# A change to a kernel

A Trainium2 kernel in raw Bass. Each change is traced through the code before it is run; then its result is given, and at the end why.

## The inputs

From the reference program:

~~~python
D_MODEL = 2048
BATCH = 1
SEQ = 512
DEPTH = 1
DEC_BATCH = 8
DEC_SEQ = 8
PAST_LEN = 2048
PAGE_SIZE = 128
N_HEADS = 8
QK_NOPE_DIM = 128
QK_ROPE_DIM = 64
V_HEAD_DIM = 128
Q_RANK = 512
KV_RANK = 256
MLA_WIDTH = N_HEADS * V_HEAD_DIM
MLA_SCALE = (QK_NOPE_DIM + QK_ROPE_DIM) ** -0.5
ROPE_THETA = 10000.0
Q_BLOCK = 128
POOL_GROUPS = 4
POOL_WINDOWS = (2, 4, 8, 16)
POOL_GROUP_DIM = 128
POOL_WIDTH = POOL_GROUPS * POOL_GROUP_DIM
POOL_STATE_LEN = 15
MEM_TOKENS = 256
MEM_HEADS = 4
MEM_HEAD_DIM = 128
MEM_WIDTH = MEM_HEADS * MEM_HEAD_DIM
D_MIX = MLA_WIDTH + POOL_WIDTH + MEM_WIDTH
D_IN = Q_RANK + KV_RANK + QK_ROPE_DIM + POOL_WIDTH + MEM_WIDTH + D_MIX
SPLIT_POINTS = (Q_RANK, Q_RANK + KV_RANK, Q_RANK + KV_RANK + QK_ROPE_DIM,
                Q_RANK + KV_RANK + QK_ROPE_DIM + POOL_WIDTH,
                Q_RANK + KV_RANK + QK_ROPE_DIM + POOL_WIDTH + MEM_WIDTH)
RMS_EPS = 1e-6
kernel_name = "hymba_mla_pool_memory_decode_step"
~~~

The reference program's inputs, by name, type and shape:

~~~text
x_prompt: float32 [1, 512, 2048]
x_sample: float32 [8, 8, 2048]
mem_prompt: float32 [1, 256, 2048]
cache_ckv: float32 [1, 160, 128, 256]
cache_krope: float32 [1, 160, 128, 64]
page_table: int32 [8, 16]
state_pool: float32 [1, 8, 15, 512]
cache_mem_k: float32 [1, 8, 256, 4, 128]
cache_mem_v: float32 [1, 8, 256, 4, 128]
attn_norm: float32 [1, 2048]
mem_norm: float32 [1, 2048]
w_in: float32 [1, 2048, 3904]
q_a_norm: float32 [1, 512]
w_q_b: float32 [1, 512, 8, 192]
kv_a_norm: float32 [1, 256]
w_k_b: float32 [1, 256, 8, 128]
w_v_b: float32 [1, 256, 8, 128]
w_pool: float32 [1, 4, 128, 128]
pool_scale: float32 [1, 512]
w_mem_kv: float32 [1, 2048, 1024]
w_out: float32 [1, 2048, 2048]
final_norm: float32 [2048]
~~~

## The kernel

This version passes the check below. Parts that the changes do not touch are left out, as marked.

~~~python
from contextlib import ExitStack
import numpy as np
import concourse.bass as bass
from concourse import mybir
F32 = mybir.dt.float32
F32R = mybir.dt.float32r
I32 = mybir.dt.int32
ALU = mybir.AluOpType
ACT = mybir.ActivationFunctionType
AX = mybir.AxisListType.X
P = 128
D = 2048
SEQ = 512
DB, DS = 8, 8
NS = DB * DS
# ... lines 16 to 19 left out
PAST, PAGE = 2048, 128
NPAGE = PAST // PAGE
NH, NOPE, ROPE, DV = 8, 128, 64, 128
QR, KVR = 512, 256
KV = KVR + ROPE
# ... lines 25 to 41 left out
def f32(ap):
    return ap.bitcast(F32)
# ... lines 44 to 52 left out
    def sem(self, name):
        one = self.held.enter_context(self.nc.semaphore(name))
        self.used.append(one)
        return one
# ... lines 57 to 64 left out
def memory_stage(nc, a, s):
    with ExitStack() as ctx:
        sb = lambda n, sh, dt=F32: ctx.enter_context(nc.sbuf_tensor(n, sh, dt))
        sem = s.sem
# ... lines 69 to 78 left out
        ident = sem("m_ident")
        with nc.Block() as block:
# ... lines 81 to 94 left out
            def _(pool):
                pool.memset(s.ident[:], 0.0).then_inc(ident, 1)
                pool.memset(s.ones[:], 1.0).then_inc(ident, 1)
                pool.wait_ge(ident, 2)
                pool.affine_select(out=s.ident[:], in_=s.ident[:], compare_op=ALU.not_equal, fill=1.0,
                                   base=0, pattern=[[-1, P]], channel_multiplier=1).then_inc(ident, 1)
                pool.wait_ge(ident, 3)
# ... lines 102 to 120 left out
            def _(dve):
# ... lines 122 to 127 left out
                for c in range(4):
                    dve.wait_ge(memx[c], 16)
                    dve.wait_ge(hi_done, 4 * c + 4)
                    for k in range(4 * c, 4 * c + 4):
                        dve.scalar_tensor_tensor(out=mlo[:, k, :], in0=mraw[:, k, :], scalar=s.gmem[:, k:k + 1],
                                                 in1=f32(mhi[:, k, :]), op0=ALU.mult, op1=ALU.subtract).then_inc(lo_done, 1)
# ... lines 134 to 176 left out
def split_hi(act, s, u0, u1):
    for u in range(u0, u1):
# ... lines 179 to 182 left out
        act.activation(s.whi[:, u % SPL, 0:w], s.wraw[:, u % RAW, 0:w], ACT.Copy).then_inc(s.w_hi, 1)
def split_lo(dve, s, u0, u1):
    for u in range(u0, u1):
# ... lines 186 to 189 left out
        dve.tensor_tensor(s.wlo[:, u % SPL, 0:w], s.wraw[:, u % RAW, 0:w], f32(s.whi[:, u % SPL, 0:w]),
                          ALU.subtract).then_inc(s.w_lo, 1)
# ... lines 192 to 196 left out
def projection_stage(nc, a, s):
    with ExitStack() as ctx:
        sb = lambda n, sh, dt=F32: ctx.enter_context(nc.sbuf_tensor(n, sh, dt))
        sem = s.sem
# ... lines 201 to 229 left out
        kv_z, kv_sq, kv_n, rope, prep = sem("p_kvz"), sem("p_kvsq"), sem("p_kvn"), sem("p_rope"), sem("p_prep")
# ... lines 231 to 239 left out
        with nc.Block() as block:
            @block.sync
            def _(sp):
# ... lines 243 to 253 left out
                sp.wait_ge(rope, 6)
# ... lines 255 to 269 left out
            def _(pool):
# ... lines 271 to 281 left out
                pool.tensor_tensor(t[0], k1, cos[:], ALU.mult).then_inc(rope, 1)
                pool.tensor_tensor(t[1], k2, sin[:], ALU.mult).then_inc(rope, 1)
                pool.tensor_tensor(t[2], k1, sin[:], ALU.mult).then_inc(rope, 1)
                pool.tensor_tensor(t[3], k2, cos[:], ALU.mult).then_inc(rope, 1)
                pool.wait_ge(rope, 4)
                pool.tensor_tensor(k1, t[0], t[1], ALU.subtract).then_inc(rope, 1)
                pool.tensor_tensor(k2, t[2], t[3], ALU.add).then_inc(rope, 1)
# ... lines 289 to 322 left out
            def _(act):
# ... lines 324 to 342 left out
                act.activation(wph[:], wpr[:], ACT.Copy).then_inc(wp_hi, 1)
# ... lines 344 to 355 left out
                for j in range(FEATS):
                    u = BASE + 2 * j + 2
                    split_hi(act, s, min(u, UNITS), min(u + 2, UNITS))
                    if j == 9:
                        act.wait_ge(tail, 1)
                        act.activation(xnat[0:STATE, 0, 0:GR * P], k4[0:STATE, 2, :], ACT.Copy).then_inc(tail_sb, 1)
                        act.activation(xnat[0:NS, 1, 0:GR * P], k4[0:NS, 3, :], ACT.Copy).then_inc(tail_sb, 1)
# ... lines 363 to 370 left out
            def _(dve):
# ... lines 372 to 376 left out
                for c in range(4):
                    dve.wait_ge(x_hi, 4 * c + 4)
                    for k in range(4 * c, 4 * c + 4):
                        dve.scalar_tensor_tensor(out=xlo[:, k, :], in0=s.mix[:, k, :], scalar=gx[:, k:k + 1],
                                                 in1=f32(xhi[:, k, :]), op0=ALU.mult, op1=ALU.subtract).then_inc(x_lo, 1)
# ... lines 382 to 387 left out
                dve.tensor_tensor(wpl[:], wpr[:], f32(wph[:]), ALU.subtract).then_inc(wp_lo, 1)
# ... lines 389 to 401 left out
                dve.wait_ge(rope, 6)
                for i in range(TT):
                    dve.tensor_scalar(gt[:, P * i:P * i + P], s.ident[:], rx[:, 3, i:i + 1], None, ALU.mult).then_inc(diag, 1)
# ... lines 405 to 408 left out
                for j in range(FEATS):
# ... lines 410 to 434 left out
                    if 0 <= g < GR:
# ... lines 436 to 439 left out
                        dve.scalar_tensor_tensor(out=gt[:, 0:SEQ], in0=sm[:, UPAD:UPAD + SEQ], scalar=1.0 / GW[g],
                                                 in1=U[:, g, UPAD:UPAD + SEQ], op0=ALU.mult, op1=ALU.subtract).then_inc(chain, 1)
# ... lines 442 to 448 left out
                        dve.tensor_tensor(dlo[:], gt[:, 0:T], f32(dhi[:]), ALU.subtract).then_inc(diff, 1)
# ... lines 450 to 521 left out
def query_stage(nc, a, s):
    with ExitStack() as ctx:
        sb = lambda n, sh, dt=F32: ctx.enter_context(nc.sbuf_tensor(n, sh, dt))
        sem = s.sem
        wqn, wqr = sb("wqn", [P, 4, NH * NOPE]), sb("wqr", [P, 4, NH * ROPE])
        wkt = sb("wkt", [P, NH, KVR])
# ... lines 528 to 531 left out
        qrt = sb("qr_tok", [NS, NH, 2 * ROPE])
        rt = sb("rope_tmp", [NS, 4, NH * 32])
        ps = lambda n, sh: ctx.enter_context(nc.psum_tensor(n, sh, F32))
        p_sum, p_qn, p_lat, p_rope, p_qrt, p_kt = (ps("p_sum", [P, 2, 512]), ps("p_qn", [P, 512]), ps("p_lat", [P, 2, 512]),
                                                   ps("p_rope", [NS, 512]), ps("p_qrt", [P, 512]), ps("p_kt", [P, 512]))
# ... lines 537 to 540 left out
        kt_ps, kt_sb, vs_done = sem("q_ktp"), sem("q_kts"), sem("q_vs")
# ... lines 542 to 545 left out
        with nc.Block() as block:
# ... lines 547 to 553 left out
            def _(act):
# ... lines 555 to 557 left out
                act.activation(s.vs_hi[:], s.kvn[0:NS, 4, 0:KVR], ACT.Copy).then_inc(vs_done, 1)
                act.wait_ge(lat_ps, 1)
                for c in range(2):
                    act.activation(hl(s.ql[:, :, c, :], 0), by_seq(p_lat[:, c, :]), ACT.Copy).then_inc(lat_hi, 1)
                act.wait_ge(qrt_ps, 1)
                act.activation(hl(s.qrs[:], 0), by_seq(p_qrt[:]), ACT.Copy).then_inc(qrt_hi, 1)
                act.wait_ge(qrt_hi, 1)
            @block.vector
            def _(dve):
# ... lines 567 to 581 left out
                dve.tensor_tensor(s.vs_lo[:], s.kvn[0:NS, 4, 0:KVR], f32(s.vs_hi[:]), ALU.subtract).then_inc(vs_done, 1)
                dve.wait_ge(kt_ps, 1)
                dve.tensor_copy(s.ckt_s[:], p_kt[:, 0:2 * NS]).then_inc(kt_sb, 1)
                dve.tensor_copy(s.krt_s[:], p_kt[0:ROPE, 2 * NS:3 * NS]).then_inc(kt_sb, 1)
# ... lines 586 to 590 left out
                for c in range(2):
                    dve.wait_ge(lat_hi, c + 1)
                    dve.tensor_tensor(hl(s.ql[:, :, c, :], 1), by_seq(p_lat[:, c, :]), f32(hl(s.ql[:, :, c, :], 0)),
                                      ALU.subtract).then_inc(lat_lo, 1)
                dve.wait_ge(qrt_hi, 1)
                dve.tensor_tensor(hl(s.qrs[:], 1), by_seq(p_qrt[:]), f32(hl(s.qrs[:], 0)), ALU.subtract).then_inc(qrt_lo, 1)
# ... lines 597 to 599 left out
            def _(pe):
                for c in range(2):
                    pe.transpose(p_kt[:, NS * c:NS * c + NS], s.kvn[0:NS, 4, P * c:P * c + P], s.ident[0:NS, 0:NS])
                pe.transpose(p_kt[0:ROPE, 2 * NS:3 * NS], s.kvn[0:NS, 4, KVR:KV], s.ident[0:NS, 0:NS]).then_inc(kt_ps, 1)
# ... lines 604 to 628 left out
                for h in range(NH):
                    last = pe.transpose(p_qrt[:, NS * h:NS * h + NS], qrt[:, h, :], s.ident[0:NS, 0:NS])
                last.then_inc(qrt_ps, 1)
def rope_heads(dve, link, q, cos, sin, tmp, out, heads, roped):
    q1, q2 = q[:, :, 0:32], q[:, :, 32:64]
    c, sn = over_heads(cos, heads), over_heads(sin, heads)
    link(dve.tensor_tensor(tmp[0], q1, c, ALU.mult))
    link(dve.tensor_tensor(tmp[1], q2, sn, ALU.mult))
    link(dve.tensor_tensor(tmp[2], q1, sn, ALU.mult))
    link(dve.tensor_tensor(tmp[3], q2, c, ALU.mult))
    for o in (0, ROPE):
# ... lines 640 to 652 stand in the diff
        low = sb("s_low", [NS, 2, 512])
        sc = sb("scores", [NS, 2, KEYS])
# ... lines 655 to 677 stand in the diff
                sp.dma_start(pages[:], a["page_table"]).then_inc(pg_in, 16)
                sp.dma_start(msk[:], a["new_mask"]).then_inc(misc_in, 16)
# ... lines 680 to 709 stand in the diff
                    if n + 1 < QUADS:
                        keys_hi(n + 1)
                    if n < QUADS:
                        act.wait_ge(sc_ps, n + 1)
# ... lines 714 to 728 stand in the diff
                        act.wait_ge(nmax, b + 1)
                        act.activation(sc[:, b % 2, :], sc[:, b % 2, :], ACT.Exp, bias=st[:, b % 2, 1:2], scale=SCALE,
                                       accum_out=st[:, b % 2, 2:3]).then_inc(exped, 1)
                    if q == 0 and 2 <= b <= DB + 1:
                        act.wait_ge(pv_half, 2 * (b - 1))
                        act.activation(otmp[:], p_o[NS:2 * NS, 0:KVR], ACT.Copy).then_inc(o_low, 1)
                act.wait_ge(o_low, DB)
            @block.vector
            def _(dve):
                k = [0]
                def link(ins):
                    k[0] += 1
                    ins.then_inc(chain, 1)
                    dve.wait_ge(chain, k[0])
                def keys_lo(n):
# ... lines 744 to 752 stand in the diff
                        m = n - VRING
# ... lines 754 to 759 stand in the diff
                        keys_lo(n + 1)
                    if n < QUADS:
                        dve.wait_ge(sc_low, n + 1)
                        if q == 0 and b >= 2:
                            dve.wait_ge(pb_ps, b - 1)
# ... lines 765 to 783 stand in the diff
                                                      scalar=-3.0e38, op0=ALU.add, op1=ALU.max, accum_out=mx[:, 4:5]))
# ... lines 785 to 792 stand in the diff
                    if q == 0 and 2 <= b <= DB + 1:
                        dve.wait_ge(o_low, b - 1)
                        dve.wait_ge(inv, b - 1)
                        if b >= 3:
                            dve.wait_ge(ot_ps, b - 2)
                        link(dve.tensor_tensor(ol[:], p_o[0:NS, 0:KVR], otmp[:], ALU.add))
                        dve.tensor_scalar(ol[:], ol[:], st[:, b % 2, 3:4], None, ALU.mult).then_inc(o_sb, 1)
# ... lines 800 to 829 stand in the diff
                        for c in range(2):
# ... lines 831 to 854 stand in the diff
                                pe.wait_ge(v_lo, m + 1)
                            pe.matmul(p_o[:, 0:KVR], pt[:, g, :], vh[:, m % VRING, g % 4, :], start=g == 0, stop=False)
                            last = pe.matmul(p_o[:, 0:KVR], pt[:, g, :], vl[:, m % VRING, g % 4, :], start=False, stop=False)
                        if half:
                            pe.matmul(p_o[:, 0:KVR], pt[0:NS, 16, :], s.vs_hi[:], start=False, stop=False)
                            last = pe.matmul(p_o[:, 0:KVR], pt[0:NS, 16, :], s.vs_lo[:], start=False, stop=True)
                        last.then_inc(pv_half, 1)
                    if q == 3 and b < DB:
                        if b:
                            pe.wait_ge(tail_low, b)
                            pe.wait_ge(nmax, b)
                        for c in range(2):
                            pe.matmul(p_m[:, 0:NS], f32(s.ql[:, b, c, :]), s.ckt_s[:, NS * c:NS * c + NS], start=c == 0, stop=False)
                        pe.matmul(p_m[:, 0:NS], f32(s.qrs[0:ROPE, b, :]), s.krt_s[:], start=False, stop=True).then_inc(tail_ps, 1)
                    if q == 0 and 2 <= b <= DB + 1:
                        pe.wait_ge(o_sb, b - 1)
# ... lines 871 to 880 stand in the diff
                        last = pe.matmul(p_s[:, 0, NS * h:NS * h + NS], wvb[:, c, DV * h:DV * h + DV],
                                         olt[:, c, h, :, :].rearrange("p b t -> p (b t)"), start=c == 0, stop=c == 1)
                last.then_inc(vb_ps, 1)
def prompt_operands_stage(nc, a, s):
    with ExitStack() as ctx:
        sb = lambda n, sh, dt=F32: ctx.enter_context(nc.sbuf_tensor(n, sh, dt))
        sem = s.sem
        wqr, wvb = sb("wqr_p", [P, 4, NH * ROPE]), sb("wvb_p", [P, 2, NH * DV])
        cos, sin = sb("cos_p", [P, TT, 32]), sb("sin_p", [P, TT, 32])
        ckt = sb("ckt_p", [P, 2, SEQ])
        qrt, tmp = sb("qr_tok_p", [P, 2, NH, 2 * ROPE]), sb("rope_tmp_p", [P, 4, NH * 32])
        ps = lambda n, sh: ctx.enter_context(nc.psum_tensor(n, sh, F32))
        p_ct, p_kr, p_q, p_v, p_t = ps("pp_ct", [P, 2, 512]), ps("pp_kr", [P, 512]), ps("pp_q", [P, 512]), ps("pp_v", [P, 2, 512]), ps("pp_t", [P, 2, 512])
        w_in, tab = [sem("o_w0"), sem("o_w1")], sem("o_tab")
        ct_ps, ct_sb, hi, lo = sem("o_ct"), sem("o_ctsb"), sem("o_hi"), sem("o_lo")
        v_ps, v_hi, v_lo = sem("o_vps"), sem("o_vhi"), sem("o_vlo")
        q_ps, chain, roped, t_ps, t_hi, t_lo = sem("o_qps"), sem("o_chain"), sem("o_roped"), sem("o_tps"), sem("o_thi"), sem("o_tlo")
        with nc.Block() as block:
            @block.sync
            def _(sp):
                sp.dma_start(wvb[:], a["w_vb"]).then_inc(w_in[0], 16)
# ... lines 902 to 909 left out
            def _(act):
                act.wait_ge(ct_ps, 1)
                act.activation(ckt[:], p_ct[:], ACT.Copy).then_inc(ct_sb, 1)
                act.activation(s.krst[0:ROPE, :], p_kr[0:ROPE, :], ACT.Copy).then_inc(hi, 1)
                act.wait_ge(ct_sb, 1)
                act.activation(s.cth[:], ckt[:], ACT.Copy).then_inc(hi, 1)
                for i in range(4):
                    act.activation(s.qah[:, i, :], s.zq[:, i, 0:SEQ], ACT.Copy).then_inc(hi, 1)
                    for j in range(2):
                        act.wait_ge(v_ps, 2 * i + j + 1)
                        act.activation(values_out(i, j)[0], p_v[:, j, :], ACT.Copy).then_inc(v_hi, 1)
                    act.wait_ge(t_ps, i + 1)
                    act.activation(turned(i, 0), p_t[:].rearrange("p a (h t) -> p (a h) t", t=P), ACT.Copy).then_inc(t_hi, 1)
                act.wait_ge(t_hi, 4)
            @block.vector
            def _(dve):
# ... lines 926 to 931 left out
                dve.tensor_tensor(s.krst[ROPE:2 * ROPE, :], p_kr[0:ROPE, :], f32(s.krst[0:ROPE, :]), ALU.subtract).then_inc(lo, 1)
                dve.wait_ge(hi, 2)
                dve.tensor_tensor(s.ctl[:], ckt[:], f32(s.cth[:]), ALU.subtract).then_inc(lo, 1)
                dve.wait_ge(tab, 32)
                for i in range(4):
                    dve.wait_ge(hi, 3 + i)
                    dve.tensor_tensor(s.qal[:, i, :], s.zq[:, i, 0:SEQ], f32(s.qah[:, i, :]), ALU.subtract).then_inc(lo, 1)
                    for j in range(2):
                        dve.wait_ge(v_hi, 2 * i + j + 1)
                        dve.tensor_tensor(values_out(i, j)[1], p_v[:, j, :], f32(values_out(i, j)[0]), ALU.subtract).then_inc(v_lo, 1)
# ... lines 942 to 948 left out
                    dve.tensor_tensor(turned(i, 1), p_t[:].rearrange("p a (h t) -> p (a h) t", t=P), f32(turned(i, 0)),
                                      ALU.subtract).then_inc(t_lo, 1)
                dve.wait_ge(t_lo, 4)
            @block.tensor
            def _(pe):
                for i in range(4):
                    for c in range(2):
                        pe.transpose(p_ct[:, c, P * i:P * i + P], s.kvn[:, i, P * c:P * c + P], s.ident[:])
                    last = pe.transpose(p_kr[0:ROPE, P * i:P * i + P], s.kvn[:, i, KVR:KV], s.ident[:])
# ... lines 958 to 960 left out
                for i in range(4):
# ... lines 962 to 968 left out
                    for j in range(2):
                        if i:
                            pe.wait_ge(v_lo, 2 * i - 1 + j)
                        for c in range(2):
                            last = pe.matmul(p_v[:, j, :], ckt[:, c, P * i:P * i + P], wvb[:, c, 512 * j:512 * j + 512],
# ... lines 974 to 978 left out
                    for h in range(NH):
                        last = pe.transpose(p_t[:, h // 4, P * (h % 4):P * (h % 4) + P], qrt[:, i % 2, h, :], s.ident[:])
                    last.then_inc(t_ps, 1)
TRI = [P * (i * (i + 1)) // 2 for i in range(5)]
def prompt_stage(nc, a, s):
    with ExitStack() as ctx:
        sb = lambda n, sh, dt=F32: ctx.enter_context(nc.sbuf_tensor(n, sh, dt))
        sem = s.sem
# ... lines 987 to 991 left out
        pth, ptl = sb("pt_hi", [P, 4, SEQ], F32R), sb("pt_lo", [P, 4, SEQ], F32R)
        st = sb("p_stat", [P, 2, 4, 4])
        ps = lambda n, sh: ctx.enter_context(nc.psum_tensor(n, sh, F32))
        p_qk, p_s, p_t, p_o = ps("pa_qk", [P, 2, 512]), ps("pa_s", [P, 2, 512]), ps("pa_t", [P, 2, 512]), ps("pa_o", [P, 512])
# ... lines 996 to 999 left out
        with nc.Block() as block:
# ... lines 1001 to 1024 left out
            def _(act):
                def weights(h):
# ... lines 1027 to 1029 left out
                    act.activation(wh[:, h % 2, :], wr[:, h % 2, :], ACT.Copy).then_inc(w_hi, 1)
                def queries_keys(h):
                    for j in range(2):
# ... lines 1033 to 1035 left out
                        act.activation(qkh[:, h % 2, j, :], p_qk[:, j, :], ACT.Copy).then_inc(qk_hi, 1)
# ... lines 1037 to 1039 left out
                for h in range(NH + 1):
# ... lines 1041 to 1049 left out
                    if h:
                        for j in range(4):
# ... lines 1052 to 1054 left out
                            act.activation(pth[:, j, P * j:SEQ], p_t[:, j % 2, P * j:SEQ], ACT.Copy).then_inc(t_hi, 1)
                act.wait_ge(t_hi, 4 * NH)
            @block.vector
            def _(dve):
                def weights(h):
# ... lines 1060 to 1062 left out
                    dve.tensor_tensor(wl[:, h % 2, :], wr[:, h % 2, :], f32(wh[:, h % 2, :]), ALU.subtract).then_inc(w_lo, 1)
                def queries_keys(h):
                    for j in range(2):
                        dve.wait_ge(qk_hi, 2 * h + j + 1)
                        dve.tensor_tensor(qkl[:, h % 2, j, :], p_qk[:, j, :], f32(qkh[:, h % 2, j, :]), ALU.subtract).then_inc(qk_lo, 1)
# ... lines 1068 to 1084 left out
                for h in range(NH + 1):
# ... lines 1086 to 1096 left out
                    if h:
                        for j in range(4):
                            dve.wait_ge(t_hi, 4 * (h - 1) + j + 1)
                            dve.tensor_tensor(ptl[:, j, P * j:SEQ], p_t[:, j % 2, P * j:SEQ], f32(pth[:, j, P * j:SEQ]),
                                              ALU.subtract).then_inc(t_lo, 1)
# ... lines 1102 to 1104 left out
                    if h:
                        dve.wait_ge(o_ps, h)
                        m = s.mix[:, h - 1, 0:SEQ]
                        dve.tensor_tensor(m, m, p_o[:], ALU.mult).then_inc(mixed, 1)
# ... lines 1109 to 1170 left out
def cross_stage(nc, a, s):
    with ExitStack() as ctx:
        sb = lambda n, sh, dt=F32: ctx.enter_context(nc.sbuf_tensor(n, sh, dt))
        sem = s.sem
# ... lines 1175 to 1187 left out
        ps = lambda n, sh: ctx.enter_context(nc.psum_tensor(n, sh, F32))
        p_s, p_t, p_o, p_c, p_d, p_e = (ps("pc_s", [P, 2, 512]), ps("pc_t", [P, 2, 512]), ps("pc_o", [P, 512]),
                                        ps("pc_c", [P, 512]), ps("pc_d", [P, 512]), ps("pc_e", [P, 512]))
        landed = [sem(f"c_in{i}") for i in range(3)]
# ... lines 1192 to 1207 left out
        with nc.Block() as block:
            @block.sync
            def _(sp):
                for u in range(UN):
# ... lines 1212 to 1217 left out
                    sp.dma_start(raw[:, u % 3, :], src).then_inc(landed[u % 3], 16)
# ... lines 1219 to 1229 left out
            def units(eng, u0, u1, high):
                for u in range(u0, u1):
                    if high:
                        eng.wait_ge(landed[u % 3], 16 * (u // 3 + 1))
# ... lines 1234 to 1237 left out
                    if high:
                        eng.activation(uh[:, u % 2, :], raw[:, u % 3, :], ACT.Copy).then_inc(u_hi, 1)
                    else:
                        eng.tensor_tensor(ul[:, u % 2, :], raw[:, u % 3, :], f32(uh[:, u % 2, :]), ALU.subtract).then_inc(u_lo, 1)
            @block.scalar
            def _(act):
                act.activation(vh[:], s.memkv[:, :, MW:2 * MW], ACT.Copy).then_inc(hi, 1)
                act.activation(qh[:], s.qm[:, :, 0:SEQ], ACT.Copy).then_inc(hi, 1)
                act.wait_ge(km_ps, 1)
                act.activation(kh[:], p_s[:].rearrange("p a (h m) -> p (a h) m", m=MT), ACT.Copy).then_inc(hi, 1)
                act.wait_ge(prep, 4)
                for g in range(2):
                    for h in range(MH):
                        act.activation(q_place(qp[0], g, h), q_source(g, h), ACT.Copy).then_inc(hi, 1)
                for part in PARTS:
# ... lines 1253 to 1261 left out
                    elif kind == "V":
# ... lines 1263 to 1265 left out
                        act.activation(pth[:], p_t[:], ACT.Copy).then_inc(t_hi, 1)
# ... lines 1267 to 1273 left out
                    elif kind == "D":
# ... lines 1275 to 1277 left out
                        for m in range(2):
                            act.activation(p_blocks(pp[0], m), p_e[:, P * m:P * m + P].rearrange("p (b r) -> p b r", r=32),
                                           ACT.Copy).then_inc(gt_hi, 1)
# ... lines 1281 to 1284 left out
                        act.activation(od[:], p_d[:], ACT.Copy).then_inc(gd_sb, 1)
                act.wait_ge(gd_sb, 2)
            @block.vector
            def _(dve):
# ... lines 1289 to 1294 left out
                dve.tensor_tensor(vl[:], s.memkv[:, :, MW:2 * MW], f32(vh[:]), ALU.subtract).then_inc(lo, 1)
                dve.wait_ge(hi, 2)
                dve.tensor_tensor(ql[:], s.qm[:, :, 0:SEQ], f32(qh[:]), ALU.subtract).then_inc(lo, 1)
                dve.wait_ge(hi, 3)
                dve.tensor_tensor(kl[:], p_s[:].rearrange("p a (h m) -> p (a h) m", m=MT), f32(kh[:]), ALU.subtract).then_inc(lo, 1)
                dve.wait_ge(prep, 4)
                for g in range(2):
                    for h in range(MH):
                        dve.wait_ge(hi, 4 + MH * g + h)
                        dve.tensor_tensor(q_place(qp[1], g, h), q_source(g, h), f32(q_place(qp[0], g, h)), ALU.subtract).then_inc(lo, 1)
                for part in PARTS:
                    kind, n = part[0], int(part[1])
                    if kind == "S":
# ... lines 1308 to 1310 left out
                        dve.tensor_reduce(st[:, n % 2, 0, :], p_s[:].rearrange("p a (i m) -> p (a i) m", m=MT), AX, ALU.max).then_inc(s_mx, 1)
# ... lines 1312 to 1315 left out
                    elif kind == "V":
                        dve.wait_ge(t_hi, n + 1)
                        dve.tensor_tensor(ptl[:], p_t[:], f32(pth[:]), ALU.subtract).then_inc(t_lo, 1)
                        dve.wait_ge(o_ps, n + 1)
                        m = s.mix[:, 12 + n, 0:SEQ]
                        dve.tensor_tensor(m, m, p_o[:], ALU.mult).then_inc(mixed, 1)
# ... lines 1322 to 1329 left out
                    elif kind == "D":
                        for m in range(2):
                            dve.wait_ge(gt_hi, 2 * n + 2)
                            dve.tensor_tensor(p_blocks(pp[1], m), p_e[:, P * m:P * m + P].rearrange("p (b r) -> p b r", r=32),
                                              f32(p_blocks(pp[0], m)), ALU.subtract).then_inc(gt_lo, 1)
# ... lines 1335 to 1414 left out
ORAW, OSPL = 4, 3
def output_stage(nc, a, s):
    with ExitStack() as ctx:
        sb = lambda n, sh, dt=F32: ctx.enter_context(nc.sbuf_tensor(n, sh, dt))
        sem = s.sem
# ... lines 1420 to 1428 left out
        landed = [sem(f"y_in{i}") for i in range(ORAW)]
# ... lines 1430 to 1436 left out
        with nc.Block() as block:
            @block.sync
            def _(sp):
                for u in range(OUT_UNITS):
# ... lines 1441 to 1445 left out
                    sp.dma_start(raw[:, u % ORAW, :].rearrange("p (k n) -> p k n", k=2), src).then_inc(landed[u % ORAW], 16)
# ... lines 1447 to 1459 left out
            def weights(eng, u, high):
                if high:
                    eng.wait_ge(landed[u % ORAW], 16 * (u // ORAW + 1))
# ... lines 1463 to 1466 left out
                if high:
                    eng.activation(wh[:, u % OSPL, :], raw[:, u % ORAW, :], ACT.Copy).then_inc(w_hi, 1)
                else:
                    eng.tensor_tensor(wl[:, u % OSPL, :], raw[:, u % ORAW, :], f32(wh[:, u % OSPL, :]), ALU.subtract).then_inc(w_lo, 1)
            def block_out(act, b):
# ... lines 1472 to 1474 left out
                act.activation(low[:], bank(b, 4)[NS:2 * NS, :], ACT.Copy).then_inc(lowd, 1)
# ... lines 1476 to 1482 left out
            def _(act):
                for u in range(OUT_UNITS):
                    weights(act, u, True)
                    if u < KD // 2:
                        for k in (2 * u, 2 * u + 1):
                            act.activation(mh[:, k, :], s.mix[:, k, 0:SEQ], ACT.Copy).then_inc(m_hi, 1)
                            act.activation(ms[:, k, 0:NS], s.mix[:, k, SEQ:T], ACT.Copy).then_inc(m_hi, 1)
# ... lines 1490 to 1497 left out
            def _(dve):
# ... lines 1499 to 1513 left out
                for u in range(OUT_UNITS):
                    weights(dve, u, False)
                    if u < KD // 2:
                        for kk in (2 * u, 2 * u + 1):
                            dve.wait_ge(m_hi, 2 * kk + 2)
                            dve.tensor_tensor(ml[:, kk, :], s.mix[:, kk, 0:SEQ], f32(mh[:, kk, :]), ALU.subtract).then_inc(m_lo, 1)
                            dve.tensor_tensor(ms[:, kk, NS:2 * NS], s.mix[:, kk, SEQ:T], f32(ms[:, kk, 0:NS]), ALU.subtract).then_inc(m_lo, 1)
# ... lines 1521 to 1554 left out
def build(nc, a, upto=9, debug=None):
    with ExitStack() as ctx:
        sb = lambda n, sh, dt=F32: ctx.enter_context(nc.sbuf_tensor(n, sh, dt))
        s = Shared(nc)
        sem = s.sem
        s.stored = [ctx.enter_context(nc.semaphore(f"stored_{n}")) for n in ("memory", "latents", "outputs")]
        s.mix = sb("mix", [P, KD, T])
        s.ident, s.ones = sb("ident", [P, P]), sb("ones", [P, P])
        with ExitStack() as mid:
# ... lines 1564 to 1566 left out
            s.kvn = mb("kvn", [P, TT, KV])
# ... lines 1568 to 1583 left out
            with ExitStack() as smp:
# ... lines 1585 to 1587 left out
                s.ckt_s, s.krt_s = qb("ckt_s", [P, 2 * NS]), qb("krt_s", [ROPE, NS])
                s.vs_hi, s.vs_lo = qb("vs_hi", [NS, KVR], F32R), qb("vs_lo", [NS, KVR], F32R)
# ... lines 1590 to 1596 left out
            with ExitStack() as pmt:
# ... lines 1598 to 1602 left out
                s.vh, s.vl = pb("vp_hi", [P, 4, NH * DV], F32R), pb("vp_lo", [P, 4, NH * DV], F32R)
# ... lines 1604 to 1616 left out
OUTPUTS = (("o_y_p", (1, SEQ, D)), ("o_y_s", (DB, DS, D)), ("o_ckv_p", (1, 1, SEQ, KVR)), ("o_kr_p", (1, 1, SEQ, ROPE)),
           ("o_pool_p", (1, 1, STATE, MW)), ("o_mk", (1, 1, MT, MH, MD)), ("o_mv", (1, 1, MT, MH, MD)),
           ("o_ckv_s", (1, DB, DS, KVR)), ("o_kr_s", (1, DB, DS, ROPE)), ("o_pool_s", (1, DB, STATE, MW)))
FLAT = {"o_y_p": (SEQ, D), "o_y_s": (NS, D), "o_ckv_p": (SEQ, KVR), "o_kr_p": (SEQ, ROPE), "o_pool_p": (STATE, MW),
        "o_mk": (MT, MW), "o_mv": (MT, MW), "o_ckv_s": (NS, KVR), "o_kr_s": (NS, ROPE), "o_pool_s": (DB, STATE, MW)}
def new_mask():
    m = np.full((NH, DS, DB, DB, DS), -1.0e30, np.float32)
    for b in range(DB):
        for t in range(DS):
            m[:, t, b, b, :t + 1] = 0.0
    return m.reshape(NS, DB, NS)
def causal_mask():
    m = np.zeros((P, SEQ), np.float32)
    m[:, SEQ - P:][np.triu_indices(P, 1)] = -1.0e30
    return m
def w_qk(w_q_b, w_k_b):
# ... lines 1633 to 1638 stand in the diff
    c = np.ascontiguousarray
    x = np.concatenate([x_prompt.reshape(SEQ, D), x_sample.reshape(NS, D)])
    w = w_in[0]
    col = lambda v: c(v.reshape(-1, P).T)
    w_kv = w[:, QR:QR + KV].reshape(KV_UNITS, 4, P, KV).transpose(0, 2, 1, 3).reshape(KV_UNITS, P, 4 * KV)
    o = QR + KV
    feats = [w[:, P * i:P * i + P] for i in range(4)] + [w[:, o + P * i:o + P * i + P] for i in range(8)]
    o += 2 * MW
    feats += [w[:, o + P * t:o + P * t + P] for t in GATE_TILE]
    w_feat = np.stack(feats).reshape(FEATS, 2, 8, P, P).transpose(0, 1, 3, 2, 4).reshape(2 * FEATS, P, 8 * P)
    pos = np.concatenate([np.arange(SEQ), np.tile(PAST + np.arange(DS), DB), np.zeros(TT * P - T)]).astype(np.float32)
    inv = np.float32(10000.0) ** (-np.arange(0, ROPE, 2, dtype=np.float32) / np.float32(ROPE))
    ang = (pos[:, None] * inv[None, :]).reshape(TT, P, ROPE // 2).transpose(1, 0, 2)
    count = np.stack([np.minimum(np.arange(UPAD) + 1, w_) for w_ in GW]).astype(np.float32)
    return {
        "x": x, "xT": c(x.T.reshape(KD, P, T).transpose(1, 0, 2)),
        "mem": mem_prompt.reshape(MT, D), "memT": c(mem_prompt.reshape(MT, D).T.reshape(KD, P, MT).transpose(1, 0, 2)),
        "attn_norm_c": col(attn_norm), "mem_norm_c": col(mem_norm), "q_a_norm_c": col(q_a_norm),
        "pool_scale_c": col(pool_scale), "kv_a_norm": kv_a_norm, "final_norm": final_norm.reshape(1, D),
        "w_mem_kv": w_mem_kv[0], "w_kv": c(w_kv), "w_feat": c(w_feat),
        "w_pool_t": c(w_pool[0].transpose(1, 0, 2)), "state_pool": state_pool[0],
        "state_t": c(state_pool[0].transpose(2, 0, 1).reshape(GR, P, DB * STATE).transpose(1, 0, 2).reshape(P, -1)),
        "cos_t": c(np.cos(ang)), "sin_t": c(np.sin(ang)),
        "w_qn": c(w_q_b[0][:, :, :NOPE].reshape(4, P, NH * NOPE).transpose(1, 0, 2)),
# ... lines 1663 to 1669 stand in the diff
        "mem_v": c(cache_mem_v[0].reshape(DB, 2, P, MW).transpose(0, 2, 1, 3).reshape(DB, P, 2 * MW)),
        "inv_count": c(np.broadcast_to(np.float32(1) / count, (P, GR, UPAD))),
    }
def kernel(**inputs):
    import concourse.bacc as bacc
    from concourse.bass_utils import run_bass_kernel_spmd
    arrays = laid_out(**{k: np.asarray(v) for k, v in inputs.items()})
    nc = bacc.Bacc("TRN2", target_bir_lowering=False, num_devices=1, dynamic_dma_scratch_size=1024)
    a = {n: nc.dram_tensor(f"in_{n}", v.shape, mybir.dt.from_np(v.dtype), kind="ExternalInput").ap() for n, v in arrays.items()}
    for n, _ in OUTPUTS:
# ... lines 1680 to 1682 left out
    return tuple(r.results[0][n].reshape(shape) for n, shape in OUTPUTS)
~~~

## The check

Each version is built for the chip and then run in the instruction-level simulator with its race detector on. The run must end, and the outputs must be finite and agree with the reference within bounds. A version can fail by a data race, a semaphore race, a deadlock, NaN or inf, wrong values, a read of memory that it has not written, or a refusal by the build. The simulator fills memory that was never written with NaN and refuses most reads of bytes that still belong to an earlier tile. The race detector takes semaphore waits and drains, with what follows from them, as order. Queue order serves between TensorE's matmuls and transposes, except in the row-tile case below; on another engine it does not order a compute instruction's write after an earlier compute instruction's read, whatever the distance. It also counts as data races, when nothing orders them, two engines on one PSUM bank and 32-partition quadrant, reads included; two matmuls from different row tiles of one tiling mode into one bank and quadrant; and two Pool instructions in which different Q7 cores both read or both write the same 16 partitions, the cores being counted from each operand's start partition. A wait on an engine's compute instruction covers its earlier compute instructions. Most reads of SBUF or PSUM bytes last written under another tensor's name are refused, padding included.

## Change 1, to the kernel above

~~~diff
--- before.py
+++ after.py
@@ -640,13 +640,14 @@
         dve.tensor_tensor(out[:, :, o:o + 32], tmp[0], tmp[1], ALU.subtract).then_inc(roped, 1)
         dve.tensor_tensor(out[:, :, o + 32:o + 64], tmp[2], tmp[3], ALU.add).then_inc(roped, 1)
 QUADS = DB * NPAGE // 4
+PW = 2 * KVR + PAGE
 VRING, KRING = 6, 3
 KEYS = PAST + NS
 def sample_stage(nc, a, s):
     with ExitStack() as ctx:
         sb = lambda n, sh, dt=F32: ctx.enter_context(nc.sbuf_tensor(n, sh, dt))
         sem = s.sem
-        kraw = sb("k_raw", [P, KRING, 4, KV])
+        kraw = sb("page_raw", [P, KRING, 4, PW])
         kth, ktl = sb("kt_hi", [P, 2, 2, 512], F32R), sb("kt_lo", [P, 2, 2, 512], F32R)
         kr = sb("kr_hl", [P, 2, 512], F32R)
         vh, vl = sb("v_hi", [P, VRING, 4, KVR], F32R), sb("v_lo", [P, VRING, 4, KVR], F32R)
@@ -655,23 +656,25 @@
         pt = sb("probs_t", [P, NPAGE + 1, 2 * NS], F32R)
         olt = sb("o_lat_t", [P, 2, NH, DB, DS])
         msk = sb("new_mask", [NS, DB, NS])
-        wvb = sb("wvb_s", [P, 2, NH * DV])
+        wvb = kraw[:, QUADS % KRING, :, :].rearrange("p j c -> p (j c)")[:, 0:2 * NH * DV].rearrange("p (c e) -> p c e", c=2)
         pages = sb("pages", [1, DB * NPAGE], I32)
         mx, st = sb("s_max", [NS, 5]), sb("s_stat", [NS, 2, 4])
         otmp, ol = sb("o_tmp", [NS, KVR]), sb("o_lat", [NS, KVR])
         ttmp = sb("tail_tmp", [NS, 2, NS])
         ps = lambda n, sh: ctx.enter_context(nc.psum_tensor(n, sh, F32))
-        p_k, p_r, p_s, p_m, p_p, p_o = (ps("ps_k", [P, 2, 512]), ps("ps_r", [P, 512]), ps("ps_s", [P, 2, 512]),
-                                        ps("ps_m", [P, 512]), ps("ps_p", [P, 512]), ps("ps_o", [P, 512]))
-        pg_in, misc_in = sem("s_pages"), sem("s_misc")
+        p_s, p_m, p_p = ps("ps_s", [P, 2, 512]), ps("ps_m", [P, 512]), ps("ps_p", [P, 2, 512])
+        p_t, p_o, p_ot = ps("ps_t", [P, 512]), ps("ps_o", [P, 512]), ps("ps_ot", [P, 512])
+        pg_in, misc_in, vb_in = sem("s_pages"), sem("s_misc"), sem("s_vbin")
         landed = [sem(f"s_landed{i}") for i in range(KRING)]
-        kt_ps, kt_hi, kt_lo, v_hi, v_lo = sem("s_ktps"), sem("s_kthi"), sem("s_ktlo"), sem("s_vhi"), sem("s_vlo")
+        kt_hi, kt_lo, kr_lo, v_hi, v_lo = sem("s_kthi"), sem("s_ktlo"), sem("s_krlo"), sem("s_vhi"), sem("s_vlo")
         sc_ps, sc_low, sc_sb = sem("s_scps"), sem("s_sclow"), sem("s_scsb")
         tail_ps, tail_low, tail_sb, chain, exped = sem("s_tailps"), sem("s_taillow"), sem("s_tailsb"), sem("s_chain"), sem("s_exp")
         nmax, inv = sem("s_nmax"), sem("s_inv")
         pa_ps, pb_ps, pt_ps, pt_hi, pt_lo = sem("s_paps"), sem("s_pbps"), sem("s_ptps"), sem("s_pthi"), sem("s_ptlo")
         pv_half, o_low, o_sb, ot_ps, ot_sb = sem("s_pv"), sem("s_olow"), sem("s_osb"), sem("s_otps"), sem("s_otsb")
         vb_ps, mixed = sem("s_vbps"), sem("s_mixed")
+        def keys_t(n):
+            return kraw[:, n % KRING, :, KVR:2 * KVR].rearrange("p j (c k) -> p j c k", c=2)
         with nc.Block() as block:
             @block.sync
             def _(sp):
@@ -680,30 +683,39 @@
                 sp.wait_ge(pg_in, 16)
                 for n in range(QUADS):
                     if n >= KRING:
-                        sp.wait_ge(kt_ps, n - KRING + 1)
-                        sp.wait_ge(v_hi, n - KRING + 1)
+                        sp.wait_ge(kt_lo, n - KRING + 1)
+                        sp.wait_ge(kr_lo, n - KRING + 1)
                         sp.wait_ge(v_lo, n - KRING + 1)
                     for j in range(4):
                         page = sp.value_load(pages[0:1, 4 * n + j:4 * n + j + 1], min_val=0, max_val=a["cache"].shape[0] - 1)
                         sp.dma_start(kraw[:, n % KRING, j, :],
                                      a["cache"][bass.ds(page, 1), :, :].rearrange("o p c -> (o p) c")).then_inc(landed[n % KRING], 16)
-                    if n == 2:
-                        sp.dma_start(wvb[:], a["w_vb"]).then_inc(misc_in, 16)
+                sp.wait_ge(kt_lo, QUADS - KRING + 1)
+                sp.wait_ge(kr_lo, QUADS - KRING + 1)
+                sp.wait_ge(v_lo, QUADS - KRING + 1)
+                sp.dma_start(wvb, a["w_vb"]).then_inc(vb_in, 16)
             @block.gpsimd
             def _(pool):
                 for n in range(QUADS):
+                    pool.wait_ge(kt_hi, 2 * n + 1)
+                    if n:
+                        pool.wait_ge(v_lo, n)
+                    pool.tensor_tensor(kr[ROPE:P, n % 2, :].rearrange("p (j k) -> p j k", j=4), kraw[ROPE:P, n % KRING, :, 2 * KVR:PW],
+                                       f32(kr[ROPE:P, n % 2, :]).rearrange("p (j k) -> p j k", j=4), ALU.subtract).then_inc(kr_lo, 1)
                     pool.wait_ge(v_hi, n + 1)
+                    pool.wait_ge(kr_lo, n + 1)
                     pool.tensor_tensor(vl[:, n % VRING, :, :], kraw[:, n % KRING, :, 0:KVR], f32(vh[:, n % VRING, :, :]),
                                        ALU.subtract).then_inc(v_lo, 1)
                 pool.wait_ge(v_lo, QUADS)
             @block.scalar
             def _(act):
                 def keys_hi(n):
-                    act.wait_ge(kt_ps, n + 1)
+                    act.wait_ge(landed[n % KRING], 64 * (n // KRING + 1))
                     if n >= 2:
                         act.wait_ge(sc_ps, n - 1)
-                    act.activation(kth[:, n % 2, :, :], p_k[:], ACT.Copy).then_inc(kt_hi, 1)
-                    act.activation(kr[0:ROPE, n % 2, :], p_r[0:ROPE, :], ACT.Copy).then_inc(kt_hi, 1)
+                    act.activation(kr[:, n % 2, :].rearrange("p (j k) -> p j k", j=4), kraw[:, n % KRING, :, 2 * KVR:PW],
+                                   ACT.Copy).then_inc(kt_hi, 1)
+                    act.activation(kth[:, n % 2, :, :].rearrange("p c (j k) -> p j c k", j=4), keys_t(n), ACT.Copy).then_inc(kt_hi, 1)
                 keys_hi(0)
                 for n in range(QUADS + 5):
                     b, q = divmod(n, 4)
@@ -714,15 +726,15 @@
                         if n >= 2:
                             act.wait_ge(sc_sb, n - 1)
                         act.activation(low[:, n % 2, :], p_s[NS:2 * NS, n % 2, :], ACT.Copy).then_inc(sc_low, 1)
-                    if q == 1 and 1 <= b <= DB:
+                    if q == 0 and 1 <= b <= DB:
                         act.wait_ge(pa_ps, b)
                         if b >= 2:
                             act.wait_ge(pv_half, 2 * (b - 1))
-                        act.activation(pt[:, 0:8, 0:NS], p_p[:].rearrange("p (g r) -> p g r", g=8), ACT.Copy).then_inc(pt_hi, 1)
-                    if q == 2 and 1 <= b <= DB:
+                        act.activation(pt[:, 0:8, 0:NS], p_p[:, 0, :].rearrange("p (g r) -> p g r", g=8), ACT.Copy).then_inc(pt_hi, 1)
+                    if q == 1 and 1 <= b <= DB:
                         act.wait_ge(pb_ps, b)
-                        act.activation(pt[:, 8:16, 0:NS], p_p[:].rearrange("p (g r) -> p g r", g=8), ACT.Copy).then_inc(pt_hi, 1)
-                        act.activation(pt[0:NS, 16, 0:NS], p_m[0:NS, 256:256 + NS], ACT.Copy).then_inc(pt_hi, 1)
+                        act.activation(pt[:, 8:16, 0:NS], p_p[:, 1, :].rearrange("p (g r) -> p g r", g=8), ACT.Copy).then_inc(pt_hi, 1)
+                        act.activation(pt[0:NS, 16, 0:NS], p_t[0:NS, 0:NS], ACT.Copy).then_inc(pt_hi, 1)
                     if q == 3 and b < DB:
                         act.wait_ge(tail_ps, b + 1)
                         act.activation(ttmp[:, 0, :], p_m[NS:2 * NS, 0:NS], ACT.Copy).then_inc(tail_low, 1)
@@ -744,9 +756,8 @@
                     dve.wait_ge(kt_hi, 2 * n + 2)
                     if n >= 2:
                         dve.wait_ge(sc_ps, n - 1)
-                    dve.tensor_tensor(ktl[:, n % 2, :, :], p_k[:], f32(kth[:, n % 2, :, :]), ALU.subtract).then_inc(kt_lo, 1)
-                    dve.tensor_tensor(kr[ROPE:2 * ROPE, n % 2, :], p_r[0:ROPE, :], f32(kr[0:ROPE, n % 2, :]),
-                                      ALU.subtract).then_inc(kt_lo, 1)
+                    dve.tensor_tensor(ktl[:, n % 2, :, :].rearrange("p c (j k) -> p j c k", j=4), keys_t(n),
+                                      f32(kth[:, n % 2, :, :]).rearrange("p c (j k) -> p j c k", j=4), ALU.subtract).then_inc(kt_lo, 1)
                 def values_hi(n):
                     dve.wait_ge(landed[n % KRING], 64 * (n // KRING + 1))
                     if n >= VRING:
@@ -754,6 +765,7 @@
                         dve.wait_ge(pv_half, 2 * (m // 4) + (1 if m % 4 < 2 else 2))
                     dve.tensor_copy(vh[:, n % VRING, :, :], kraw[:, n % KRING, :, 0:KVR]).then_inc(v_hi, 1)
                 keys_lo(0)
+                values_hi(0)
                 for n in range(QUADS + 5):
                     b, q = divmod(n, 4)
                     if n + 1 < QUADS:
@@ -765,19 +777,19 @@
                         dve.tensor_tensor_reduce(out=sc[:, b % 2, 512 * q:512 * q + 512], in0=p_s[0:NS, n % 2, :],
                                                  in1=low[:, n % 2, :], scale=1.0, scalar=-3.0e38, op0=ALU.add, op1=ALU.max,
                                                  accum_out=mx[:, q:q + 1]).then_inc(sc_sb, 1)
+                    if q == 0 and 1 <= b <= DB:
+                        dve.wait_ge(pt_hi, 3 * b - 2)
+                        dve.tensor_tensor(pt[:, 0:8, NS:2 * NS], p_p[:, 0, :].rearrange("p (g r) -> p g r", g=8),
+                                          f32(pt[:, 0:8, 0:NS]), ALU.subtract).then_inc(pt_lo, 1)
                     if q == 1 and 1 <= b <= DB:
-                        dve.wait_ge(pt_hi, 3 * b - 2)
-                        dve.tensor_tensor(pt[:, 0:8, NS:2 * NS], p_p[:].rearrange("p (g r) -> p g r", g=8),
-                                          f32(pt[:, 0:8, 0:NS]), ALU.subtract).then_inc(pt_lo, 1)
-                    if q == 2 and 1 <= b <= DB:
                         dve.wait_ge(pt_hi, 3 * b)
-                        dve.tensor_tensor(pt[:, 8:16, NS:2 * NS], p_p[:].rearrange("p (g r) -> p g r", g=8),
+                        dve.tensor_tensor(pt[:, 8:16, NS:2 * NS], p_p[:, 1, :].rearrange("p (g r) -> p g r", g=8),
                                           f32(pt[:, 8:16, 0:NS]), ALU.subtract).then_inc(pt_lo, 1)
-                        dve.tensor_tensor(pt[0:NS, 16, NS:2 * NS], p_m[0:NS, 256:256 + NS], f32(pt[0:NS, 16, 0:NS]),
+                        dve.tensor_tensor(pt[0:NS, 16, NS:2 * NS], p_t[0:NS, 0:NS], f32(pt[0:NS, 16, 0:NS]),
                                           ALU.subtract).then_inc(pt_lo, 1)
                     if q == 3 and b < DB:
                         if b == 0:
-                            dve.wait_ge(misc_in, 32)
+                            dve.wait_ge(misc_in, 16)
                         dve.wait_ge(tail_low, b + 1)
                         link(dve.tensor_tensor(ttmp[:, 1, :], p_m[0:NS, 0:NS], ttmp[:, 0, :], ALU.add))
                         link(dve.tensor_tensor_reduce(out=sc[:, b % 2, PAST:KEYS], in0=ttmp[:, 1, :], in1=msk[:, b, :], scale=1.0,
@@ -785,8 +797,8 @@
                         dve.wait_ge(sc_sb, n + 1)
                         link(dve.reduce_max(st[:, b % 2, 0:1], mx[:], AX))
                         dve.tensor_scalar(st[:, b % 2, 1:2], st[:, b % 2, 0:1], -SCALE, None, ALU.mult).then_inc(nmax, 1)
-                    if n < QUADS:
-                        values_hi(n)
+                    if n + 1 < QUADS:
+                        values_hi(n + 1)
                     if q == 0 and 1 <= b <= DB:
                         dve.wait_ge(exped, b)
                         dve.reciprocal(st[:, (b - 1) % 2, 3:4], st[:, (b - 1) % 2, 2:3]).then_inc(inv, 1)
@@ -800,30 +812,19 @@
                         dve.wait_ge(ot_ps, b - 1)
                         for c in range(2):
                             dve.tensor_copy(olt[:, c, :, b - 2, :],
-                                            p_m[:, 384 + NS * c:384 + NS * c + NS].rearrange("p (h t) -> p h t", h=NH)).then_inc(ot_sb, 1)
+                                            p_ot[:, NS * c:NS * c + NS].rearrange("p (h t) -> p h t", h=NH)).then_inc(ot_sb, 1)
                 dve.wait_ge(vb_ps, 1)
                 mixs = s.mix[:, 0:NH, SEQ:T]
                 dve.tensor_tensor(mixs, mixs, p_s[:, 0, :].rearrange("p (h t) -> p h t", h=NH), ALU.mult).then_inc(mixed, 1)
                 dve.wait_ge(mixed, 1)
             @block.tensor
             def _(pe):
-                def transpose_keys(n):
-                    pe.wait_ge(landed[n % KRING], 64 * (n // KRING + 1))
-                    if n:
-                        pe.wait_ge(kt_lo, 2 * n)
-                    for j in range(4):
-                        for c in range(2):
-                            pe.transpose(p_k[:, c, P * j:P * j + P], kraw[:, n % KRING, j, P * c:P * c + P], s.ident[:])
-                        last = pe.transpose(p_r[0:ROPE, P * j:P * j + P], kraw[:, n % KRING, j, KVR:KV], s.ident[:])
-                    last.then_inc(kt_ps, 1)
-                transpose_keys(0)
                 for n in range(QUADS + 5):
                     b, q = divmod(n, 4)
-                    if n + 1 < QUADS:
-                        transpose_keys(n + 1)
                     if n < QUADS:
                         pe.wait_ge(kt_hi, 2 * n + 2)
-                        pe.wait_ge(kt_lo, 2 * n + 2)
+                        pe.wait_ge(kr_lo, n + 1)
+                        pe.wait_ge(kt_lo, n + 1)
                         if n >= 2:
                             pe.wait_ge(sc_sb, n - 1)
                         out = p_s[:, n % 2, :]
@@ -831,24 +832,25 @@
                             pe.matmul(out, s.ql[:, b, c, :], kth[:, n % 2, c, :], start=c == 0, stop=False)
                             pe.matmul(out, s.ql[:, b, c, :], ktl[:, n % 2, c, :], start=False, stop=False)
                         pe.matmul(out, s.qrs[:, b, :], kr[:, n % 2, :], start=False, stop=True).then_inc(sc_ps, 1)
-                    if q == 1 and 1 <= b <= DB:
+                    if q == 0 and 1 <= b <= DB:
                         pe.wait_ge(exped, b)
                         if b >= 2:
                             pe.wait_ge(pt_lo, 3 * (b - 1))
                         for g in range(8):
-                            last = pe.transpose(p_p[:, NS * g:NS * g + NS], sc[:, (b - 1) % 2, P * g:P * g + P], s.ident[0:NS, 0:NS])
+                            last = pe.transpose(p_p[:, 0, NS * g:NS * g + NS], sc[:, (b - 1) % 2, P * g:P * g + P], s.ident[0:NS, 0:NS])
                         last.then_inc(pa_ps, 1)
-                    if q == 2 and 1 <= b <= DB:
-                        pe.wait_ge(pt_lo, 3 * b - 2)
+                    if q == 1 and 1 <= b <= DB:
                         for g in range(8):
-                            pe.transpose(p_p[:, NS * g:NS * g + NS], sc[:, (b - 1) % 2, P * (8 + g):P * (9 + g)], s.ident[0:NS, 0:NS])
-                        pe.transpose(p_m[0:NS, 256:256 + NS], sc[:, (b - 1) % 2, PAST:KEYS], s.ident[0:NS, 0:NS]).then_inc(pb_ps, 1)
-                    if q in (2, 3) and 1 <= b <= DB:
-                        half = q - 2
+                            pe.transpose(p_p[:, 1, NS * g:NS * g + NS], sc[:, (b - 1) % 2, P * (8 + g):P * (9 + g)], s.ident[0:NS, 0:NS])
+                        pe.transpose(p_t[0:NS, 0:NS], sc[:, (b - 1) % 2, PAST:KEYS], s.ident[0:NS, 0:NS]).then_inc(pb_ps, 1)
+                    if q in (1, 2) and 1 <= b <= DB:
+                        half = q - 1
                         if half:
                             pe.wait_ge(pt_lo, 3 * b)
-                        elif b >= 2:
-                            pe.wait_ge(o_sb, b - 1)
+                        else:
+                            pe.wait_ge(pt_lo, 3 * b - 2)
+                            if b >= 2:
+                                pe.wait_ge(o_sb, b - 1)
                         for g in range(8 * half, 8 * half + 8):
                             m = 4 * (b - 1) + g // 4
                             if g % 4 == 0:
@@ -871,10 +873,10 @@
                         if b >= 3:
                             pe.wait_ge(ot_sb, 2 * (b - 2))
                         for c in range(2):
-                            last = pe.transpose(p_m[:, 384 + NS * c:384 + NS * c + NS], ol[:, P * c:P * c + P], s.ident[0:NS, 0:NS])
+                            last = pe.transpose(p_ot[:, NS * c:NS * c + NS], ol[:, P * c:P * c + P], s.ident[0:NS, 0:NS])
                         last.then_inc(ot_ps, 1)
                 pe.wait_ge(ot_sb, 2 * DB)
-                pe.wait_ge(misc_in, 32)
+                pe.wait_ge(vb_in, 16)
                 pe.wait_ge(sc_sb, QUADS)
                 for h in range(NH):
                     for c in range(2):
@@ -1633,6 +1635,10 @@
     q = w_q_b[:, :, :NOPE].reshape(4, P, NH, NOPE).transpose(2, 1, 0, 3).reshape(NH, P, 4 * NOPE)
     k = w_k_b.reshape(2, P, NH, NOPE).transpose(2, 1, 0, 3).reshape(NH, P, 2 * NOPE)
     return np.concatenate([q, k], axis=-1)
+def page_rows(ckv, krope):
+    by_channel = ckv.transpose(0, 2, 1).reshape(-1, 2, P, PAGE).transpose(0, 2, 1, 3).reshape(-1, P, 2 * PAGE)
+    rope = krope.transpose(0, 2, 1)
+    return np.concatenate([ckv, by_channel, np.concatenate([rope, rope], axis=1)], axis=-1)
 def laid_out(x_prompt, x_sample, mem_prompt, cache_ckv, cache_krope, page_table, state_pool, cache_mem_k, cache_mem_v,
              attn_norm, mem_norm, w_in, q_a_norm, w_q_b, kv_a_norm, w_k_b, w_v_b, w_pool, pool_scale, w_mem_kv, w_out,
              final_norm):
@@ -1663,7 +1669,7 @@
         "w_qr": c(w_q_b[0][:, :, NOPE:].reshape(4, P, NH * ROPE).transpose(1, 0, 2)),
         "w_kbt": c(w_k_b[0].transpose(2, 1, 0)), "w_kb": c(w_k_b[0].reshape(2, P, NH * NOPE).transpose(1, 0, 2)),
         "w_vb": c(w_v_b[0].reshape(2, P, NH * DV).transpose(1, 0, 2)),
-        "cache": np.concatenate([cache_ckv[0], cache_krope[0]], axis=-1),
+        "cache": page_rows(cache_ckv[0], cache_krope[0]),
         "page_table": page_table.astype(np.int32).reshape(1, DB * NPAGE), "new_mask": new_mask(),
         "causal": causal_mask(), "w_qk": w_qk(w_q_b[0], w_k_b[0]), "w_out": w_out[0],
         "mem_kt": c(cache_mem_k[0].transpose(0, 3, 2, 1).reshape(DB, P, MH * MT)),
~~~

### Trace

1. Hunks in order.
- `PW = 2*256+128 = 640`. `kraw` becomes "page_raw" [P,3,4,640]. `wvb` becomes a view of slot `QUADS % KRING`.
- PSUM is redivided: `p_s` 2 banks, `p_m` 1, `p_p` 2, `p_t` 1, `p_o` 1, `p_ot` 1. `kt_ps` goes; `kr_lo` and `vb_in` come. `keys_t` is a view of columns 256:512.
- SP: new refill waits, and the `w_vb` load moves to the end. Pool: a new subtract on partitions 64:128.
- ACT and DVE read keys from `kraw`. The probability steps move one trip earlier (q 1,2 to 0,1), and `values_hi` leads by one trip.
- PE loses `transpose_keys`; PV moves to q 1,2. The host gains `page_rows`.

2. Space and banks. PSUM: 2+1+2+1+1+1 = 8 banks, exactly the eight of a partition. SBUF: `kraw` goes from 15360 to 30720 B and `wvb` gives back 8192, so +7168 B per partition. Several allocations of `build` are left out, so the total cannot be formed.

3. Layout. `by_channel` is [page, c, p, key] turned to [page, p, c, key], so row p holds c*128+key. `keys_t` splits "p j (c k)" the same way, and `kth` takes "p c (j k) -> p j c k", so column j*128+k of chunk c is key k of page j. Rope is duplicated over rows 0:64 and 64:128, columns 512:640. Row width is 256+256+128 = 640 = PW. Values stay at 0:KVR. The key patterns have three free dims beside the partition; `s3s3d3_tt` carries 3-D patterns, so the DVE subtract fits. Its two SBUF inputs both start at partition 0.

4. `kr` in place. ACT writes all 128 partitions of `kr[:, n % 2]` as the odd increment of `kt_hi` (2n+1), then `kth` (2n+2). Pool waits `kt_hi, 2 * n + 1`, then overwrites 64:128 with raw minus hi: hi stays in 0:64, lo in 64:128, the split that the removed code had. ScalarE is strict FIFO, so 2n+1 can only mean the `kr` write of n. Is the rewrite for n+2 ordered? ACT waits `sc_ps, n - 1` (in its own n), and PE raised that after `kr_lo` and `kt_lo` of quad n-2, so both Pool and DVE were finished.

5. Pool cores. Operands that start at 64 put cores 0-3 on partitions 64:128, while the `vl` subtract puts cores 4-7 there, and both read `kraw`. Do they meet? Inside a trip `pool.wait_ge(kr_lo, n + 1)` stands between them; between trips `pool.wait_ge(v_lo, n)` does. The Trainium skill's GPSIMD page says consecutive Pool instructions are no barrier between cores; a completion wait is present in both directions. All three operands of the new op start at 64.

6. Slot refill. At n=3 SP waits `kt_lo` 1, `kr_lo` 1, `v_lo` 1. `kt_lo` 1 followed `kt_hi` 2, so ACT's two reads of quad 0 are past; `v_lo` 1 followed `v_hi` 1, so DVE's copy is past. The removed `v_hi` wait is thus implied, and the removed `kt_ps` wait guarded PE reads that no longer exist. `landed[i]` gains 64 per round, and no new round starts before both ACT and DVE have passed the old one.

7. `wvb`. 32 % 3 = 2; the last quad in slot 2 is 29. SP waits each of the three for 32-3+1 = 30, that is quads 0..29. 2048 of the slot's 2560 elements are used, under one tensor's name. PE waits `vb_in, 16` before reading. `misc_in` now has only the mask DMA, so 16 is its full count.

8. Probabilities, b=1. PE at n=4 waits `exped` 1, transposes into `p_p` bank 0, `pa_ps` 1. ACT n=4 raises `pt_hi` 1; DVE n=4 waits 3*1-2 = 1 and raises `pt_lo` 1. PE n=5 fills bank 1 and `p_t`, `pb_ps` 1; ACT makes `pt_hi` 3; DVE waits 3 and makes `pt_lo` 3. The `pt_lo` wait formerly ahead of the second transposes guarded one shared bank; now bank 1 is separate. Its old readers from b-1 are covered by `pt_lo, 3 * (b - 1)` one trip earlier. PV half 0 at n=5 waits `pt_lo` 1, half 1 at n=6 waits 3. Overwriting `pt` at b=2 waits `pv_half` 2. `p_ot` is rewritten only after `ot_sb, 2 * (b - 2)`, and `p_m` after `tail_low` and `nmax`.

9. Does the earlier `values_hi` lock up? `values_hi(6)` at DVE n=5 has m=0 and waits `pv_half` 1. PE reaches it in n=5 needing `kt_lo` 6 (DVE n=4), `pt_lo` 1 (DVE n=4), `v_lo` 2: all earlier. `values_hi(8)` at n=7 waits 2, from PE n=6, which needs `pt_lo` 3 from DVE n=5. `values_hi(10)` at n=9 waits 3, from PE n=9, needing `o_sb` 1 and `pt_lo` 4 from DVE n=8. Pool's `kr` for quad n stands behind `vl` of n-1, hence `values_hi(n-1)` at DVE n-2, before PE n wants it.

10. Middle trip n=8. PE: scores, `exped` 2, `pa_ps` 2, then the wait on `o_sb` 1. DVE: `keys_lo(9)`, reduce with `pb_ps` 1, `pt_hi` 4 (after `pa_ps` 2, already raised), `values_hi(9)` with `pv_half` 2, `exped` 2, `o_low` 1 (ACT after `pv_half` 2), `o_sb` 1, then `ot_ps` 1, which PE now gives. No cycle. The score buffer is rewritten at q 0 only after `pb_ps, b - 1`.

11. Last trips. n=31 sets `exped` 8; n=32 first half, 33 second plus PV half 0, 34 half 1; n=36 (b=9, q=0) closes batch 7's output. `range(37)` reaches it. `p_s[:, 0]` is reused after `sc_sb` 32, so both score readers are gone.

12. Weighing. The riskiest access is the Pool subtract from partition 64 beside `vl`, closed by the `kr_lo` and `v_lo` waits. The aliased `wvb` is closed by the three waits at 30. The remaining doubt is the 7168 B in an unseen total. No fault was found in the printed lines, so the forecast is that the check will be met.

Verdict before the run: it passes the check (chance of passing: 83 in 100).

### Result

The version passed the check.

## Why change 1 passed

A near version failed with a data race:

~~~text
PsumBankConflict: PSUM bank conflict (core 0): DVE READ(ps_m) and the earlier PE WRITE(ps_m) both use PSUM bank 2, partitions 0-31, and nothing orders them: the earlier instruction is PE instruction #3354 and engine DVE is only synchronized with PE instructions through #3340.
Prior Instruction I-7891 :  PE Matmult out=[dt.float32@ps_m_set+256:[[512, 64], [1, 64]]] in=[dt.float32@ident_set:[[128, 64], [1, 64]], dt.float32@scores_set+4160:[[4224, 64], [1, 64]]] start_tensor_calc=True stop_tensor_calc=True is_transpose=True tile_size=(64, 64) tile_position=(0, 0)  update:S[s_pbps]++1
[cut]
~~~

From that version to this one (the hunks that bear on the fault; 2 others are left out):

~~~diff
--- before.py
+++ after.py
@@ -663,5 +663,6 @@
         ttmp = sb("tail_tmp", [NS, 2, NS])
         ps = lambda n, sh: ctx.enter_context(nc.psum_tensor(n, sh, F32))
-        p_s, p_m, p_p, p_o = ps("ps_s", [P, 2, 512]), ps("ps_m", [P, 512]), ps("ps_p", [P, 512]), ps("ps_o", [P, 512])
+        p_s, p_m, p_p = ps("ps_s", [P, 2, 512]), ps("ps_m", [P, 512]), ps("ps_p", [P, 2, 512])
+        p_t, p_o, p_ot = ps("ps_t", [P, 512]), ps("ps_o", [P, 512]), ps("ps_ot", [P, 512])
         pg_in, misc_in, vb_in = sem("s_pages"), sem("s_misc"), sem("s_vbin")
         landed = [sem(f"s_landed{i}") for i in range(KRING)]
@@ -812,5 +813,5 @@
                         for c in range(2):
                             dve.tensor_copy(olt[:, c, :, b - 2, :],
-                                            p_m[:, 384 + NS * c:384 + NS * c + NS].rearrange("p (h t) -> p h t", h=NH)).then_inc(ot_sb, 1)
+                                            p_ot[:, NS * c:NS * c + NS].rearrange("p (h t) -> p h t", h=NH)).then_inc(ot_sb, 1)
                 dve.wait_ge(vb_ps, 1)
                 mixs = s.mix[:, 0:NH, SEQ:T]
@@ -837,17 +838,18 @@
                             pe.wait_ge(pt_lo, 3 * (b - 1))
                         for g in range(8):
-                            last = pe.transpose(p_p[:, NS * g:NS * g + NS], sc[:, (b - 1) % 2, P * g:P * g + P], s.ident[0:NS, 0:NS])
+                            last = pe.transpose(p_p[:, 0, NS * g:NS * g + NS], sc[:, (b - 1) % 2, P * g:P * g + P], s.ident[0:NS, 0:NS])
                         last.then_inc(pa_ps, 1)
                     if q == 1 and 1 <= b <= DB:
-                        pe.wait_ge(pt_lo, 3 * b - 2)
                         for g in range(8):
-                            pe.transpose(p_p[:, NS * g:NS * g + NS], sc[:, (b - 1) % 2, P * (8 + g):P * (9 + g)], s.ident[0:NS, 0:NS])
-                        pe.transpose(p_m[0:NS, 256:256 + NS], sc[:, (b - 1) % 2, PAST:KEYS], s.ident[0:NS, 0:NS]).then_inc(pb_ps, 1)
+                            pe.transpose(p_p[:, 1, NS * g:NS * g + NS], sc[:, (b - 1) % 2, P * (8 + g):P * (9 + g)], s.ident[0:NS, 0:NS])
+                        pe.transpose(p_t[0:NS, 0:NS], sc[:, (b - 1) % 2, PAST:KEYS], s.ident[0:NS, 0:NS]).then_inc(pb_ps, 1)
                     if q in (1, 2) and 1 <= b <= DB:
                         half = q - 1
                         if half:
                             pe.wait_ge(pt_lo, 3 * b)
-                        elif b >= 2:
-                            pe.wait_ge(o_sb, b - 1)
+                        else:
+                            pe.wait_ge(pt_lo, 3 * b - 2)
+                            if b >= 2:
+                                pe.wait_ge(o_sb, b - 1)
                         for g in range(8 * half, 8 * half + 8):
                             m = 4 * (b - 1) + g // 4
@@ -872,5 +874,5 @@
                             pe.wait_ge(ot_sb, 2 * (b - 2))
                         for c in range(2):
-                            last = pe.transpose(p_m[:, 384 + NS * c:384 + NS * c + NS], ol[:, P * c:P * c + P], s.ident[0:NS, 0:NS])
+                            last = pe.transpose(p_ot[:, NS * c:NS * c + NS], ol[:, P * c:P * c + P], s.ident[0:NS, 0:NS])
                         last.then_inc(ot_ps, 1)
                 pe.wait_ge(ot_sb, 2 * DB)
~~~

The riskiest place is PSUM. In the near version `p_m` held both the output transposes at columns 384 onward and the tail-probability transpose at column 256. Its `dve.wait_ge(ot_ps, b - 1)` stands at the end of DVE's q == 0 trip, before the copy into `olt`. PE's next-trip waits (`pt_lo, 3 * b - 2`) are met by a subtract that DVE issues earlier in that same q == 0 trip, so nothing holds PE behind the copy.

The message names `dt.float32@ps_m_set+256`, `scores_set+4160` (2112 + 2048, so an even b) and `update:S[s_pbps]++1`. From #3340 to #3354 is 14 instructions: five score matmuls, eight transposes, then this one. So #3340 is likely the last output transpose, and the unnamed DVE read the `olt` copy.

Here the copy reads `p_ot` and PE writes `p_t[0:NS, 0:NS]`, in different banks. `pe.wait_ge(ot_sb, 2 * (b - 2))` and `pe.wait_ge(pt_lo, 3 * (b - 1))` order the reuse of each. In the kernel before the change the transpose came at q == 2, after a `pt_lo` from q == 1, which DVE issued behind the copy.

The rule, two engines on one bank and quadrant unordered, is in the message and the PSUM page. No run shows the chip.

The trace in hindsight. Step 8 decided the banks, though only partly. It is false where it says the `pt_lo` wait, now moved behind the second transposes, "guarded one shared bank". It guarded two: besides `p_p`, the q == 2 transpose into `p_m` was kept behind the DVE copy of columns 384 onward, because the `pt_lo` it waited for was issued at q == 1, after that copy. Step 8 names the reuse of `p_ot` and `p_m`, but never why the tail transpose leaves the bank of the output transposes. Step 12 therefore ranks the Pool subtract as riskiest and misses this pair. The other numbers recount correctly. The pass settles the doubt of steps 2 and 12 about 7168 more bytes, whose total rested on left-out lines.

To carry over. When work is moved one trip earlier, list every PSUM bank the moved writes share with another engine's reads, and check that the awaited increment is issued after those reads, or that the banks differ.
